# A change to a kernel

A Trainium2 kernel in raw Bass. Each change is traced through the code before it is run; then its result is given, and at the end why.

## The inputs

From the reference program:

~~~python
D_MODEL = 1024
BATCH = 1
SEQ = 1024
DEPTH = 1
DEC_BATCH = 1
DEC_SEQ = 32
PAST_LEN = 512
CHUNK = 64
NORM_EPS = 1e-6
ML_HEADS = 4
ML_HEAD_DIM = 128
ML_WIDTH = ML_HEADS * ML_HEAD_DIM
SWA_HEADS = 8
SWA_KV_HEADS = 2
SWA_GROUP = SWA_HEADS // SWA_KV_HEADS
SWA_HEAD_DIM = 64
SWA_WIDTH = SWA_HEADS * SWA_HEAD_DIM
SWA_KV_WIDTH = SWA_KV_HEADS * SWA_HEAD_DIM
WINDOW = 128
WINDOW_CHUNKS = WINDOW // CHUNK
ROPE_THETA = 500000.0
ROPE_DIM = SWA_HEAD_DIM // 4
MIX_WIDTH = ML_WIDTH + SWA_WIDTH
IN_SPLITS = (ML_WIDTH, 2 * ML_WIDTH, 3 * ML_WIDTH, 4 * ML_WIDTH, 4 * ML_WIDTH + ML_HEADS, 4 * ML_WIDTH + 2 * ML_HEADS, 4 * ML_WIDTH + 2 * ML_HEADS + SWA_WIDTH, 4 * ML_WIDTH + 2 * ML_HEADS + SWA_WIDTH + SWA_KV_WIDTH)
IN_COLS = 4 * ML_WIDTH + 2 * ML_HEADS + SWA_WIDTH + 2 * SWA_KV_WIDTH
PEER_HEADS = 8
N_KEYS = 128
N_EXPERTS = N_KEYS * N_KEYS
PEER_TOPK = 16
PEER_KEY_DIM = 256
PEER_HALF = PEER_KEY_DIM // 2
PEER_BLOCK = 128
~~~

The reference program's inputs, by name, type and shape:

~~~text
x_prompt: float32 [1, 1024, 1024]
x_sample: float32 [1, 32, 1024]
cache_swa_k: float32 [1, 1, 128, 2, 64]
cache_swa_v: float32 [1, 1, 128, 2, 64]
state_mlstm_c: float32 [1, 1, 4, 128, 128]
state_mlstm_n: float32 [1, 1, 4, 128]
state_mlstm_m: float32 [1, 1, 4]
norm_mix_w: float32 [1, 1024]
w_in: float32 [1, 1024, 2824]
mlstm_if_bias: float32 [1, 8]
mlstm_norm_w: float32 [1, 512]
swa_sinks: float32 [1, 8]
w_out: float32 [1, 1024, 1024]
norm_ffn_w: float32 [1, 1024]
peer_w_q: float32 [1, 1024, 2048]
peer_sub_keys_1: float32 [1, 128, 128]
peer_sub_keys_2: float32 [1, 128, 128]
peer_u: float32 [1, 16384, 1024]
peer_v: float32 [1, 16384, 1024]
norm_final_w: float32 [1024]
~~~

## The kernel

This version passes the check below. Parts that the changes do not touch are left out, as marked.

~~~python
from contextlib import ExitStack
import concourse.bass as bass
import numpy as np
from concourse import mybir
F32 = mybir.dt.float32
U32 = mybir.dt.uint32
I32 = mybir.dt.int32
ALU = mybir.AluOpType
ACT = mybir.ActivationFunctionType
AX = mybir.AxisListType
P = 128
D = 1024
DC = D // P
SEQ = 1024
DEC = 32
PAST = 512
MH, MD = 4, 128
MW = MH * MD
QH, KVH, HD = 8, 2, 64
# ... lines 20 to 24 left out
COLS = 4 * MW + 2 * MH + QH * HD + 2 * KVH * HD
# ... lines 26 to 30 left out
PH, NK, TOPK = 8, 128, 16
QC = 2 * PH
EPS = 1e-6
BIG = 1e30
LOW = -3.0e38
TILES = 1 + SEQ // P
# ... lines 37 to 46 stand in the diff
    xp_d = x_prompt.rearrange("a s d -> (a s) d")
    xs_d = x_sample.rearrange("a s d -> (a s) d")
    u_d = peer_u.rearrange("a e d -> (a e) d")
    v_d = peer_v.rearrange("a e d -> (a e) d")
    proj_d = nc.dram_tensor("proj_scratch", (TILES * P, COLS), F32, kind="Internal").ap()
    with ExitStack() as ctx:
        def sb(name, shape, dt=F32):
            return ctx.enter_context(nc.sbuf_tensor(name, shape, dt))
# ... lines 55 to 63 stand in the diff
        cat = sb("cat", [P, D])
        h2 = sb("h2", [P, D])
        reg = sb("reg", [P, 3588])
# ... lines 67 to 77 left out
        qT = pj[:, 0:2048].rearrange("p (c t) -> p c t", c=QC)
        vx = sb("vx", [P, MH, 129])
        ct = sb("ct", [P, MH, 129])
        mb = sb("mb", [P, MH])
        mrow = sb("mrow", [MH, 1])
        ktw = sb("ktw", [P, 2 * P])
        vprev = sb("vprev", [P, P])
        kprev = sb("kprev", [P, P])
        sc = sb("sc", [P, QC, NK])
        rot = sb("rot", [P, 2 * ROT])
# ... lines 88 to 94 stand in the diff
        ea = sb("ea", [P, 12])
# ... lines 96 to 98 left out
        nr = sb("nr", [P, 4])
# ... lines 100 to 107 left out
        r2 = sb("r2", [P, 2, TOPK])
        idx = sb("idx", [P, 4, TOPK], U32)
# ... lines 110 to 112 left out
        dots = sb("dots", [P, 2, TOPK])
        gl = sb("gl", [P, TOPK])
        coef = sb("coef", [P, 2, TOPK])
        diag = sb("diag", [P, NV, P])
        yo = sb("yo", [P, D])
# ... lines 118 to 124 stand in the diff
        iota_i = sb("iota_i", [P, TOPK], I32)
        iota = sb("iota", [P, TOPK])
        bias8 = sb("bias8", [P, 8])
        sink8 = sb("sink8", [P, QH])
        mnw = sb("mnw", [P, MW])
        ffw = sb("ffw", [P, D])
        fiw = sb("fiw", [P, D])
        kT = sb("kT", [P, 2, NK])
        epsc = sb("epsc", [P, 1])
        x1 = [ring[:, b, :] for b in range(2)]
# ... lines 135 to 156 stand in the diff
        qk_transposed, mqT_ready, mkT_ready = sem("qk_transposed"), sem("mqT_ready"), sem("mkT_ready")
        sums_ready, qk_ready, grow_ready = sem("sums_ready"), sem("qk_ready"), sem("grow_ready")
        gb_ready, dT_ready, exparg_ready, ex_ready = sem("gb_ready"), sem("dT_ready"), sem("exparg_ready"), sem("ex_ready")
        wT_ready, num_ready, inter_ready = sem("wT_ready"), sem("num_ready"), sem("inter_ready")
        ssq_ready, dc_ready, state_ready, mrms_ready = sem("ssq_ready"), sem("dc_ready"), sem("state_ready"), sem("mrms_ready")
        rope_ready, qr_ready, swa_transposed = sem("rope_ready"), sem("qr_ready"), sem("swa_transposed")
        sqT_ready, skT_ready, swa_scored = sem("sqT_ready"), sem("skT_ready"), sem("swa_scored")
        smarg_ready, probs_ready, probs_transposed = sem("smarg_ready"), sem("probs_ready"), sem("probs_transposed")
        pT_act, pT_dve, attn_ready, cat_ready = sem("pT_act"), sem("pT_dve"), sem("attn_ready"), sem("cat_ready")
        rows_transposed, t8_act, t8_dve = sem("rows_transposed"), sem("t8_act"), sem("t8_dve")
        mixed_ready, x2_ready, rms2_ready, h2_ready = sem("mixed_ready"), sem("x2_ready"), sem("rms2_ready"), sem("h2_ready")
        query_ready, qT_ready, keys_scored, sc_ready = sem("query_ready"), sem("qT_ready"), sem("keys_scored"), sem("sc_ready")
        topk_done, pool_step, dve_step = sem("topk_done"), sem("pool_step"), sem("dve_step")
        u_in = [sem(f"u_in{i}") for i in range(NU)]
        v_in = [sem(f"v_in{i}") for i in range(NV)]
        u_free, v_free = sem("u_free"), sem("v_free")
        dots_done, gelu_ready, coef_ready, diag_ready = sem("dots_done"), sem("gelu_ready"), sem("coef_ready"), sem("diag_ready")
        acc_set, acc_done, yrms_ready, y_ready, y_out = sem("acc_set"), sem("acc_done"), sem("yrms_ready"), sem("y_ready"), sem("y_out")
        outs_done, st_ready, st_copied, st_out = sem("outs_done"), sem("st_ready"), sem("st_copied"), sem("st_out")
        def copy_probs(eng, half, n):
            copy = eng.copy if half == 0 else eng.tensor_copy
            src = mx[:, 2 * half:2 * half + 2, :].rearrange("p b (h w t) -> p (b h) w t", h=2, w=2)
            dst = pT[:, 4 * half:4 * half + 4, :, :]
            copy(dst[:, :, 0, 0:n], src[:, :, 0, 0:n])
            copy(dst[0:n, :, 1, 0:n], src[0:n, :, 1, 0:n])
# ... lines 182 to 192 stand in the diff
                if isinstance(m, int) and m == 0:
# ... lines 194 to 229 stand in the diff
                sp.dma_start(pj[0:n, :], proj_d[bass.ds(m * P, n), :]).then_inc(p_in, 16)
                sp.dma_start(rot[0:n, :], rot_tab[bass.ds(m * P, n), :]).then_inc(p_in, 16)
            def load_x(m):
                sp.wait_ge(acc_set, m)
                sp.dma_start(xt[:, :], xp_d[bass.ds((m - 1) * P, P), :]).then_inc(x_in, 16)
            def store_y(m):
                sp.wait_ge(y_ready, m + 1)
                sp.dma_start(y[bass.ds(m * P, P), :], yo[:, :]).then_inc(y_out, 16)
            def store_state(c, n_, m_, count):
                sp.wait_ge(st_copied, count)
# ... lines 240 to 250 stand in the diff
            store_state(cs, ns, ms, 1)
# ... lines 252 to 260 left out
            sp.dma_start(vp[0, 0].rearrange("s g d -> s (g d)"), vprev[:, :]).then_inc(outs_done, 16)
# ... lines 262 to 264 left out
            sp.wait_ge(outs_done, 16 * 6)
# ... lines 266 to 279 stand in the diff
            pool.memset(wmask[0:CHUNK, :, WIN + CHUNK:], -BIG)
# ... lines 281 to 283 left out
            pool.memset(wmask[:, 0, 0:WIN], -BIG)
# ... lines 285 to 316 stand in the diff
            def rms1(m, b, n, nth):
                act.wait_ge(x1_in[b], 16 * nth)
                if not (isinstance(m, int) and m == 0):
                    act.wait_ge(h1_ready, m)
                if not (isinstance(m, int) and m < 2):
                    act.wait_ge(chunk_ready, 6 * (m - 1))
                S.activation(hT1[b][0:n, :, :].rearrange("p k t -> p (k t)"), x1[b][0:n, :], ACT.Square, accum_out=nr[0:n, 0:1])
                act.drain()
                S.activation(nr[0:n, 1:2], nr[0:n, 0:1], ACT.Sqrt, scale=1.0 / D, bias=epsc[0:n, 0:1])
# ... lines 326 to 356 stand in the diff
                S.copy(cat[0:MH, 512:640], mx[0:MH, 1, 0:P])
                act.drain().then_inc(st_copied, 1)
            def mix(s, m, n):
# ... lines 360 to 418 left out
                elif 33 <= s <= 36:
                    g = s - 33
                    act.wait_ge(query_ready, 4 * m + g + 1)
                    S.copy(qT[:, 4 * g:4 * g + 4, 0:n], mx[:, g, :].rearrange("p (c t) -> p c t", c=4)[:, :, 0:n])
# ... lines 423 to 435 stand in the diff
                    S.activation(gl[:, :], dots[:, h % 2, :], ACT.Gelu)
                    act.drain().then_inc(gelu_ready, 1)
                    for k in range(TOPK):
# ... lines 439 to 448 stand in the diff
                    act.wait_ge(y_out, 16 * m)
                S.activation(yo[:, :], acc[:, :], ACT.Square, accum_out=yr[:, 0:1])
# ... lines 451 to 457 stand in the diff
            with act.Fori(0, TILES - 2) as j:
# ... lines 459 to 462 left out
        def _(dve):
# ... lines 464 to 466 left out
            dve.wait_ge(pool_const, 1)
            dve.wait_ge(const_in, 16 * 8)
# ... lines 469 to 474 stand in the diff
                V.reciprocal(nr[0:n, 2:3], nr[0:n, 1:2])
                dve.drain()
                V.scalar_tensor_tensor(h1[b][0:n, :], x1[b][0:n, :], nr[0:n, 2:3], nmw[0:n, :], ALU.mult, ALU.mult)
# ... lines 478 to 515 stand in the diff
                    V.tensor_tensor(g8[0:n, :], pj[0:n, OFF_G:OFF_SQ], bias8[0:n, :], ALU.add)
# ... lines 517 to 519 left out
                    V.scalar_tensor_tensor(gab[0:n, 0, :], g8[0:n, 4:8], -1.0, g8[0:n, 4:8], ALU.mult, ALU.max)
# ... lines 521 to 527 stand in the diff
                    dve.drain().then_inc(mkT_ready, 1)
# ... lines 529 to 645 left out
                elif s == 29:
                    dve.wait_ge(rms2_ready, m + 1)
                    V.reciprocal(nr[0:n, 2:3], nr[0:n, 1:2])
# ... lines 649 to 655 stand in the diff
                dve.drain()
                if part == 0:
                    if m is not None:
                        dve.wait_ge(sc_ready, m + 1)
                        dve.sem_inc(dve_step, 1)
# ... lines 661 to 694 left out
                elif part == 9:
                    for a in range(2):
                        V.tensor_tensor(oh[:, a], oh[:, a], bc(i2f[:, a, :].unsqueeze(1), P, TOPK, TOPK), ALU.mult)
# ... lines 698 to 704 stand in the diff
                V.reciprocal(ez[:, 1:2], ez[:, 0:1])
                dve.drain()
                V.scalar_tensor_tensor(coef[:, h % 2, :], gl[:, :], ez[:, 1:2], ew[:, :], ALU.mult, ALU.mult)
                dve.drain().then_inc(coef_ready, 1)
            def finish(m):
# ... lines 710 to 712 left out
                V.scalar_tensor_tensor(yo[:, :], acc[:, :], yr[:, 2:3], fiw[:, :], ALU.mult, ALU.mult)
# ... lines 714 to 743 stand in the diff
            dve.wait_ge(st_out, 16 * 3)
# ... lines 745 to 748 left out
            tile(0, DEC, (1, P))
# ... lines 750 to 756 stand in the diff
            T = nc.tensor
            def transpose1(m, b, n):
                pe.wait_ge(h1_ready, m + 1)
                if not (isinstance(m, int) and m == 0):
# ... lines 761 to 804 stand in the diff
                for h in range(MH):
                    T.transpose(mx[:, 0, h * P:(h + 1) * P], ct[:, h, 0:MD], ident[:, :])
                T.transpose(mx[0:MH, 1, 0:P], ct[:, :, MD:MD + 1].rearrange("p h a -> p (h a)"), ident[:, :]).then_inc(st_ready, 1)
            def mix(s, m, n):
                if s == 1:
# ... lines 810 to 814 left out
                    for a, off in ((0, OFF_Q), (1, OFF_K)):
                        for h in range(MH):
                            last = T.transpose(mx[:, 2 + a, h * P:h * P + n], pj[0:n, off + h * MD:off + (h + 1) * MD], ident[0:n, 0:n])
# ... lines 818 to 827 stand in the diff
                    for h in range(MH):
# ... lines 829 to 853 left out
                elif s == 14:
# ... lines 855 to 857 left out
                    T.transpose(mx[:, 1, 0:n], pj[0:n, OFF_SK:OFF_SV], ident[0:n, 0:n]).then_inc(swa_transposed, 1)
# ... lines 859 to 887 left out
                elif s in (25, 26):
                    half = s - 25
                    if half == 0:
# ... lines 891 to 897 stand in the diff
                        last.then_inc(mixed_ready, 1)
                elif 32 <= s <= 35:
# ... lines 900 to 905 stand in the diff
                            last = T.matmul(mx[:, s - 32, i * P:i * P + n], wq_s[:, k, c * NK:(c + 1) * NK], t8[:, k, 0:n], start=k == 0, stop=k == DC - 1)
                    last.then_inc(query_ready, 1)
# ... lines 908 to 914 stand in the diff
                if not (isinstance(m, int) and m == 0):
                    pe.wait_ge(y_ready, m)
# ... lines 917 to 938 stand in the diff
# ... lines 939 to 970 left out
~~~

## The check

Each version is built for the chip and then run in the instruction-level simulator with its race detector on. The run must end, and the outputs must be finite and agree with the reference within bounds. A version can fail by a data race, a semaphore race, a deadlock, NaN or inf, wrong values, a read of memory that it has not written, or a refusal by the build. The simulator fills memory that was never written with NaN and refuses most reads of bytes that still belong to an earlier tile.

## Change 1, to the kernel above

~~~diff
--- before.py
+++ after.py
@@ -37,10 +37,20 @@
 NU = 4
 NV = 4
 STEPS = 39
-LAST_SLOT = 90
+EARLY = 25
 PC = [(c, min(512, COLS - c)) for c in range(0, COLS, 512)]
-def step_at(slot):
-    return [s for s in range(STEPS) if s * LAST_SLOT // STEPS == slot]
+SPREAD = {0: 16, 1: 90}
+LAG = TOPK + 2
+BESIDE = [[0, 1], [2, 3], [4, 5], [6, 7, 8], [9, 10], [11, 12, 13, 14], [15, 16], [17, 18, 19], [20, 21], [22, 23], [24], []]
+def heads_of(m):
+    return PH * DEC // P if isinstance(m, int) and m == 0 else PH
+def heads_before(m):
+    return 0 if isinstance(m, int) and m == 0 else PH * m - (PH - PH * DEC // P)
+def ring_head(m, h):
+    return h if isinstance(m, int) and m == 0 else h + PH * DEC // P
+def step_at(slot, m):
+    spread = SPREAD[0 if isinstance(m, int) and m == 0 else 1]
+    return [s for s in range(STEPS) if s * spread // STEPS == slot]
 def program(nc, x_prompt, x_sample, cache_k, cache_v, st_c, st_n, st_m, norm_mix_w, w_in, if_bias, mnorm_w, sinks,
             w_out, norm_ffn_w, w_q, keys_1, keys_2, peer_u, peer_v, norm_final_w, rot_tab,
             y, kp, vp, cp, np_, mp, ks, vs, cs, ns, ms):
@@ -55,9 +65,9 @@
         def sem(name):
             return ctx.enter_context(nc.semaphore(name))
         weights = sb("weights", [P, DC * 2 * PH * NK + DC * D])
-        win_s = weights[:, 0:DC * COLS].rearrange("p (k c) -> p k c", k=DC)
-        wq_s = weights[:, 0:DC * QC * NK].rearrange("p (k c) -> p k c", k=DC)
-        wout_s = weights[:, DC * QC * NK:].rearrange("p (k c) -> p k c", k=DC)
+        win_s = [weights[:, DC * c0:DC * (c0 + w)].rearrange("p (k c) -> p k c", k=DC) for c0, w in PC]
+        wout_s = weights[:, 0:DC * D].rearrange("p (k c) -> p k c", k=DC)
+        wq_s = weights[:, DC * D:].rearrange("p (k c) -> p k c", k=DC)
         ring = sb("ring", [P, NU + NV, D])
         pj = sb("pj", [P, COLS])
         xt = sb("xt", [P, D])
@@ -88,7 +98,7 @@
         rt = reg[:, 1024:1024 + 4 * (QH + KVH) * ROT].rearrange("p (i h r) -> p i h r", i=4, r=ROT)
         g8 = sb("g8", [P, 8])
         gab = sb("gab", [P, 3, MH])
-        lf = sb("lf", [P, MH])
+        lf = sb("lf", [P, 2, MH])
         acol = sb("acol", [P, MH])
         bsum = sb("bsum", [P, 8])
         rows = sb("rows", [MH, 3, P])
@@ -118,7 +128,7 @@
         yr = sb("yr", [P, 3])
         ident = sb("ident", [P, P])
         triu = sb("triu", [P, P])
-        ntriu = sb("ntriu", [P, P])
+        rept = sb("rept", [P, P])
         dmask = sb("dmask", [P, P])
         ones = sb("ones", [P, P])
         wmask = sb("wmask", [P, 2, 2 * P])
@@ -135,22 +145,22 @@
         h1 = [ring[:, 2 + b, :] for b in range(2)]
         hT1 = [ring[:, 4 + b, :].rearrange("p (k t) -> p k t", k=DC) for b in range(2)]
         nmw = ring[:, 6, :]
-        po = [pj[:, :], reg[:, 0:COLS]]
-        r1 = nr
+        po = [(sc[:, :, :].rearrange("p c k -> p (c k)") if c < 4 else yo)[:, c % 4 * 512:c % 4 * 512 + PC[c][1]] for c in range(6)]
         mx = ctx.enter_context(nc.psum_tensor("mx", [P, 4, 512], F32))
         h2p = ctx.enter_context(nc.psum_tensor("h2p", [P, D], F32))
         acc = ctx.enter_context(nc.psum_tensor("acc", [P, D], F32))
-        pbank = [mx[:, 2, :], mx[:, 3, :], h2p[:, 0:512], h2p[:, 512:], acc[:, 0:512], acc[:, 512:]]
+        pbank = [acc[:, c % 2 * 512:c % 2 * 512 + PC[c][1]] for c in range(6)]
         bcol, blast = mx[:, 0, 0:4], mx[:, 0, 4:8]
         gcol, glast = mx[:, 0, 8:12], mx[:, 0, 12:16]
         brow, arow = mx[0:MH, 0, 16:144], mx[0:MH, 0, 144:272]
         const_in, pool_const, const_ready = sem("const_in"), sem("pool_const"), sem("const_ready")
-        win_in, x1_in = sem("win_in"), [sem("x1_in0"), sem("x1_in1")]
+        win_in, x1_in = [sem(f"win_in{c}") for c in range(6)], [sem("x1_in0"), sem("x1_in1")]
         rms1_ready, h1_ready, h1_transposed = sem("rms1_ready"), sem("h1_ready"), sem("h1_transposed")
         hT1_act, hT1_dve, chunk_ready = sem("hT1_act"), sem("hT1_dve"), sem("chunk_ready")
         chunk_act, chunk_dve = sem("chunk_act"), sem("chunk_dve")
-        proj_out, po_free = sem("proj_out"), sem("po_free")
-        w2_in, keysT_ready, keysT_done = sem("w2_in"), sem("keysT_ready"), sem("keysT_done")
+        proj_out = [sem(f"proj_out{c}") for c in range(6)]
+        wout_in, wq_in, h2p_set = sem("wout_in"), sem("wq_in"), sem("h2p_set")
+        keysT_ready = sem("keysT_ready")
         state_in, stateT_ready, state_set = sem("state_in"), sem("stateT_ready"), sem("state_set")
         p_in, x_in = sem("p_in"), sem("x_in")
         gates_ready, softplus_ready, lf_ready = sem("gates_ready"), sem("softplus_ready"), sem("lf_ready")
@@ -182,11 +192,6 @@
         block = ctx.enter_context(nc.Block())
         @block.sync
         def _(sp):
-            for dst, src in ((nmw, norm_mix_w[0]), (ffw[:, :], norm_ffn_w[0]), (fiw[:, :], norm_final_w),
-                             (mnw[:, :], mnorm_w[0]), (bias8[:, :], if_bias[0]), (sink8[:, :], sinks[0])):
-                sp.dma_start(dst, src.partition_broadcast(P)).then_inc(const_in, 16)
-            sp.dma_start(cat[:, 0:P], keys_1[0]).then_inc(const_in, 16)
-            sp.dma_start(cat[:, P:2 * P], keys_2[0]).then_inc(const_in, 16)
             def load_x1(m, b):
                 if not isinstance(m, int) or m >= 2:
                     sp.wait_ge(h1_ready, m - 1)
@@ -194,36 +199,6 @@
                     sp.dma_start(x1[b][0:DEC, :], xs_d).then_inc(x1_in[b], 16)
                 else:
                     sp.dma_start(x1[b], xp_d[bass.ds((m - 1) * P, P), :]).then_inc(x1_in[b], 16)
-            def store_proj(m, b, n):
-                sp.wait_ge(chunk_act, 3 * m + 3)
-                sp.wait_ge(chunk_dve, 3 * m + 3)
-                sp.dma_start(proj_d[bass.ds(m * P, n), :], po[b][0:n, :]).then_inc(proj_out, 16)
-                sp.wait_ge(proj_out, 16 * (m + 1))
-                sp.sem_inc(po_free, 1)
-            sp.sem_inc(po_free, 2)
-            load_x1(0, 0)
-            load_x1(1, 1)
-            for k in range(DC):
-                sp.dma_start(win_s[:, k, :], w_in[0, k * P:(k + 1) * P, :]).then_inc(win_in, 16)
-            load_x1(2, 0)
-            store_proj(0, 0, DEC)
-            with sp.Fori(0, TILES // 2 - 1) as j:
-                load_x1(2 * j + 3, 1)
-                store_proj(2 * j + 1, 1, P)
-                load_x1(2 * j + 4, 0)
-                store_proj(2 * j + 2, 0, P)
-            store_proj(TILES - 2, 1, P)
-            store_proj(TILES - 1, 0, P)
-            sp.wait_ge(chunk_ready, 6 * TILES)
-            sp.dma_start(wout_s, w_out[0].rearrange("(k p) c -> p k c", p=P)).then_inc(w2_in, 16)
-            sp.dma_start(wq_s, w_q[0].rearrange("(k p) c -> p k c", p=P)).then_inc(w2_in, 16)
-            sp.wait_ge(keysT_done, 1)
-            sp.dma_start(cat[:, 0:MW].rearrange("e (h d) -> e h d", h=MH), st_c[0, 0].rearrange("h e d -> e h d")).then_inc(state_in, 16)
-            sp.dma_start(cat[0:MH, 512:640], st_n[0, 0]).then_inc(state_in, 16)
-            sp.dma_start(cat[:, 640:768], cache_k[0, 0].rearrange("s g d -> s (g d)")).then_inc(state_in, 16)
-            sp.dma_start(vprev[:, :], cache_v[0, 0].rearrange("s g d -> s (g d)")).then_inc(state_in, 16)
-            sp.dma_start(mb[:, :], st_m[0, 0].partition_broadcast(P)).then_inc(state_in, 16)
-            sp.dma_start(mrow[:, :], st_m[0, 0].rearrange("(h a) -> h a", a=1)).then_inc(state_in, 16)
             def load_p(m, n):
                 if not (isinstance(m, int) and m == 0):
                     sp.wait_ge(keys_scored, m)
@@ -240,11 +215,57 @@
                 sp.dma_start(c[0, 0].rearrange("h e d -> e h d"), cat[:, 0:MW].rearrange("e (h d) -> e h d", h=MH)).then_inc(st_out, 16)
                 sp.dma_start(n_[0, 0], cat[0:MH, 512:640]).then_inc(st_out, 16)
                 sp.dma_start(m_[0, 0].rearrange("(h a) -> h a", a=1), mrow[:, :]).then_inc(st_out, 16)
-            load_p(0, DEC)
-            sp.wait_ge(const_ready, 1)
+            load_x1(0, 0)
+            for dst, src in ((nmw, norm_mix_w[0]), (ffw[:, :], norm_ffn_w[0]), (fiw[:, :], norm_final_w),
+                             (mnw[:, :], mnorm_w[0]), (bias8[:, :], if_bias[0]), (sink8[:, :], sinks[0])):
+                sp.dma_start(dst, src.partition_broadcast(P)).then_inc(const_in, 16)
+            sp.dma_start(h2[:, 0:P], keys_1[0]).then_inc(const_in, 16)
+            sp.dma_start(h2[:, P:2 * P], keys_2[0]).then_inc(const_in, 16)
+            for c, (c0, w) in enumerate(PC):
+                sp.dma_start(win_s[c], w_in[0, :, c0:c0 + w].rearrange("(k p) c -> p k c", p=P)).then_inc(win_in[c], 16)
+                if c == 1:
+                    load_x1(1, 1)
+            def store_proj(m, n, c):
+                sp.wait_ge(chunk_dve if c % 2 else chunk_act, 3 * m + c // 2 + 1)
+                c0, w = PC[c]
+                sp.dma_start(proj_d[bass.ds(m * P, n), c0:c0 + w], po[c][0:n, :]).then_inc(proj_out[c], 16)
+            sp.dma_start(cat[:, 0:MW].rearrange("e (h d) -> e h d", h=MH), st_c[0, 0].rearrange("h e d -> e h d")).then_inc(state_in, 16)
+            sp.dma_start(cat[0:MH, 512:640], st_n[0, 0]).then_inc(state_in, 16)
+            sp.dma_start(cat[:, 640:768], cache_k[0, 0].rearrange("s g d -> s (g d)")).then_inc(state_in, 16)
+            sp.dma_start(vprev[:, :], cache_v[0, 0].rearrange("s g d -> s (g d)")).then_inc(state_in, 16)
+            sp.dma_start(mb[:, :], st_m[0, 0].partition_broadcast(P)).then_inc(state_in, 16)
+            sp.dma_start(mrow[:, :], st_m[0, 0].rearrange("(h a) -> h a", a=1)).then_inc(state_in, 16)
+            sp.wait_ge(pool_const, 1)
             sp.dma_start(xt[0:DEC, :], xs_d).then_inc(x_in, 16)
             for old, new in ((cache_k, ks), (cache_v, vs)):
                 sp.dma_start(new[0, 0, 0:WIN - DEC], old[0, 0, DEC:WIN]).then_inc(outs_done, 16)
+            load_x1(2, 0)
+            for c in range(6):
+                store_proj(0, DEC, c)
+            for c in range(6):
+                sp.wait_ge(proj_out[c], 16)
+            load_p(0, DEC)
+            for m in (1, 2):
+                load_x1(m + 2, m % 2)
+                for c in range(6):
+                    store_proj(m, P, c)
+            with sp.Fori(0, TILES // 2 - 2) as j:
+                for i in (0, 1):
+                    load_x1(2 * j + i + 5, (i + 1) % 2)
+                    for c in range(6):
+                        store_proj(2 * j + i + 3, P, c)
+            for c in range(6):
+                store_proj(TILES - 2, P, c)
+            for c in range(6):
+                sp.wait_ge(chunk_ready, 6 * (TILES - 1) + c + 1)
+                if c == 1:
+                    sp.dma_start(wout_s, w_out[0].rearrange("(k p) c -> p k c", p=P)).then_inc(wout_in, 16)
+                elif c > 1:
+                    k = 2 * (c - 2)
+                    sp.dma_start(wq_s[:, k:k + 2, :], w_q[0, k * P:(k + 2) * P, :].rearrange("(k p) c -> p k c", p=P)).then_inc(wq_in, 16)
+                store_proj(TILES - 1, P, c)
+            for c in range(6):
+                sp.wait_ge(proj_out[c], 16 * TILES)
             sp.wait_ge(rope_ready, 1)
             sp.dma_start(ks[0, 0, WIN - DEC:WIN].rearrange("s g d -> s (g d)"), pj[0:DEC, OFF_SK:OFF_SV]).then_inc(outs_done, 16)
             sp.dma_start(vs[0, 0, WIN - DEC:WIN].rearrange("s g d -> s (g d)"), pj[0:DEC, OFF_SV:COLS]).then_inc(outs_done, 16)
@@ -266,14 +287,13 @@
             sp.wait_ge(y_out, 16 * TILES)
         @block.gpsimd
         def _(pool):
-            for t, v in ((ident, 0.0), (triu, 1.0), (ntriu, -1.0), (dmask, 0.0), (ones, 1.0), (wmask, 0.0), (sc, 0.0),
-                         (h2, 0.0), (dots, 0.0), (xt, 0.0), (ea, 0.0)):
+            for t, v in ((ident, 0.0), (triu, 1.0), (rept, 0.0), (dmask, 0.0), (ones, 1.0), (wmask, 0.0), (xt, 0.0), (ea, 0.0)):
                 pool.memset(t[:], v)
             pool.iota(iota_i[:, :], [[1, TOPK]], base=0, channel_multiplier=0)
             pool.drain()
             pool.affine_select(out=ident[:, :], in_=ident[:, :], compare_op=ALU.not_equal, fill=1.0, base=0,
                                pattern=[[-1, P]], channel_multiplier=1)
-            for t, fill in ((triu, 0.0), (ntriu, 0.0), (dmask, BIG)):
+            for t, fill in ((triu, 0.0), (dmask, BIG)):
                 pool.affine_select(out=t[:, :], in_=t[:, :], compare_op=ALU.is_ge, fill=fill, base=0,
                                    pattern=[[1, P]], channel_multiplier=-1)
             pool.drain()
@@ -285,32 +305,32 @@
             pool.drain().then_inc(pool_const, 1)
             pool.sem_inc(u_free, NU)
             pool.sem_inc(v_free, NV)
-            def gather_u(g, h, k, n):
+            def gather_u(g, h, k):
                 if k == 0:
                     pool.wait_ge(topk_done, g + 1)
                 pool.wait_ge(u_free, TOPK * g + k + 1)
                 pool.sem_inc(pool_step, 1)
-                pool.indirect_dma_start(ring[0:n, k % NU, :], None, u_d,
-                                        bass.IndirectOffsetOnAxis(ap=idx[0:n, h % 4, k:k + 1], axis=0)).then_inc(u_in[k % NU], 16)
-            def gather_v(g, h, k, n):
+                pool.indirect_dma_start(ring[:, k % NU, :], None, u_d,
+                                        bass.IndirectOffsetOnAxis(ap=idx[:, h % 4, k:k + 1], axis=0)).then_inc(u_in[k % NU], 16)
+            def gather_v(g, h, k):
                 pool.wait_ge(v_free, TOPK * g + k + 1)
                 pool.sem_inc(pool_step, 1)
-                pool.indirect_dma_start(ring[0:n, NU + k % NV, :], None, v_d,
-                                        bass.IndirectOffsetOnAxis(ap=idx[0:n, h % 4, k:k + 1], axis=0)).then_inc(v_in[k % NV], 16)
-            def tile(m, n, last):
-                for h in range(PH):
+                pool.indirect_dma_start(ring[:, NU + k % NV, :], None, v_d,
+                                        bass.IndirectOffsetOnAxis(ap=idx[:, h % 4, k:k + 1], axis=0)).then_inc(v_in[k % NV], 16)
+            def tile(m, last):
+                heads = heads_of(m)
+                for h in range(heads):
+                    g = heads_before(m) + h
                     for k in range(TOPK):
-                        if h < PH - 1:
-                            gather_u(PH * m + h + 1, h + 1, k, n)
-                        elif not last:
-                            gather_u(PH * (m + 1), 0, k, P)
-                        gather_v(PH * m + h, h, k, n)
+                        if h < heads - 1 or not last:
+                            gather_u(g + 1, ring_head(m, h + 1), k)
+                        gather_v(g, ring_head(m, h), k)
             for k in range(TOPK):
-                gather_u(0, 0, k, DEC)
-            tile(0, DEC, False)
+                gather_u(0, 0, k)
+            tile(0, False)
             with pool.Fori(0, TILES - 2) as j:
-                tile(j + 1, P, False)
-            tile(TILES - 1, P, True)
+                tile(j + 1, False)
+            tile(TILES - 1, True)
         @block.scalar
         def _(act):
             S = nc.scalar
@@ -326,31 +346,24 @@
                 act.drain().then_inc(rms1_ready, 1)
             def hT1_copy(m, b, n):
                 act.wait_ge(h1_transposed, m + 1)
-                S.copy(hT1[b][:, 0:4, 0:n], mx[:, 0, :].rearrange("p (k t) -> p k t", k=4)[:, :, 0:n])
+                S.copy(hT1[b][:, 0:4, 0:n], h2p[:, 0:512].rearrange("p (k t) -> p k t", k=4)[:, :, 0:n])
                 act.drain().then_inc(hT1_act, 1)
-            def chunk_copy(m, b, n, c):
+            def chunk_copy(m, n, c):
                 act.wait_ge(chunk_ready, 6 * m + c + 1)
-                act.wait_ge(po_free, m + 1)
-                c0, w = PC[c]
-                S.copy(po[b][0:n, c0:c0 + w], pbank[c][0:n, 0:w])
+                if not (isinstance(m, int) and m == 0):
+                    act.wait_ge(proj_out[c], 16 * m)
+                S.copy(po[c][0:n, :], pbank[c][0:n, :])
                 act.drain().then_inc(chunk_act, 1)
-            def proj_tile(m, b, n, nth, last=False):
+            def proj_tile(m, b, n, nth, beside=None, last=False):
                 if not last:
                     rms1(m + 1, 1 - b, P, nth)
-                chunk_copy(m, b, n, 0)
-                chunk_copy(m, b, n, 2)
-                if not last:
-                    hT1_copy(m + 1, 1 - b, P)
-                chunk_copy(m, b, n, 4)
-            act.wait_ge(const_ready, 1)
-            rms1(0, 0, DEC, 1)
-            hT1_copy(0, 0, DEC)
-            proj_tile(0, 0, DEC, 1)
-            with act.Fori(0, TILES // 2 - 1) as j:
-                proj_tile(2 * j + 1, 1, P, j + 2)
-                proj_tile(2 * j + 2, 0, P, j + 2)
-            proj_tile(TILES - 2, 1, P, TILES // 2 + 1)
-            proj_tile(TILES - 1, 0, P, 0, last=True)
+                for c in range(6):
+                    if c == 3 and not last:
+                        hT1_copy(m + 1, 1 - b, P)
+                    if c % 2 == 0:
+                        chunk_copy(m, n, c)
+                    for s in beside[c] if beside else ():
+                        mix(s, 0, DEC)
             def copy_state_out(count):
                 act.wait_ge(st_ready, count)
                 S.copy(cat[:, 0:MW], mx[:, 0, :])
@@ -423,13 +436,16 @@
                     act.drain().then_inc(qT_ready, 1)
                 elif s == 38:
                     act.wait_ge(keys_scored, m + 1)
-                    if not (isinstance(m, int) and m == 0):
-                        act.wait_ge(topk_done, PH * m)
-                    S.copy(sc[0:n, :, :].rearrange("p c k -> p (c k)"), mx[0:n, :, :].rearrange("p b c -> p (b c)"))
+                    if isinstance(m, int) and m == 0:
+                        S.copy(sc[:, 0:4, :].rearrange("p c k -> p (c k)"), mx[:, 0, :])
+                    else:
+                        act.wait_ge(topk_done, heads_before(m))
+                        S.copy(sc[:, :, :].rearrange("p c k -> p (c k)"), mx[:, :, :].rearrange("p b c -> p (b c)"))
                     act.drain().then_inc(sc_ready, 1)
             def tile(m, n, nxt):
-                for h in range(PH):
-                    g = PH * m + h
+                one = rept if isinstance(m, int) and m == 0 else ident
+                for h in range(heads_of(m)):
+                    g = heads_before(m) + h
                     act.wait_ge(dots_done, g + 1)
                     act.wait_ge(topk_done, g + 1)
                     S.activation(ew[:, :], top[:, h % 2, :], ACT.Exp, bias=ntop[:, h % 2:h % 2 + 1], accum_out=ez[:, 0:1])
@@ -439,10 +455,10 @@
                         if k == 0:
                             act.wait_ge(coef_ready, g + 1)
                         act.wait_ge(v_free, TOPK * g + k + 1)
-                        S.activation(diag[:, k % NV, :], ident[:, :], ACT.Copy, scale=coef[:, h % 2, k:k + 1])
+                        S.activation(diag[:, k % NV, :], one[:, :], ACT.Copy, scale=coef[:, h % 2, k:k + 1])
                         act.drain().then_inc(diag_ready, 1)
                         if nxt:
-                            for s in step_at(TOPK * h + k):
+                            for s in step_at(TOPK * h + k, m):
                                 mix(s, *nxt)
                 act.wait_ge(acc_done, m + 1)
                 if not (isinstance(m, int) and m == 0):
@@ -451,7 +467,18 @@
                 act.drain()
                 S.activation(yr[:, 1:2], yr[:, 0:1], ACT.Sqrt, scale=1.0 / D, bias=epsc[:, 0:1])
                 act.drain().then_inc(yrms_ready, 1)
-            for s in range(STEPS):
+            act.wait_ge(const_ready, 1)
+            rms1(0, 0, DEC, 1)
+            hT1_copy(0, 0, DEC)
+            proj_tile(0, 0, DEC, 1)
+            proj_tile(1, 1, P, 2, BESIDE[:6])
+            proj_tile(2, 0, P, 2, BESIDE[6:])
+            with act.Fori(0, TILES // 2 - 2) as j:
+                proj_tile(2 * j + 3, 1, P, j + 3)
+                proj_tile(2 * j + 4, 0, P, j + 3)
+            proj_tile(TILES - 2, 1, P, TILES // 2 + 1)
+            proj_tile(TILES - 1, 0, P, 0, last=True)
+            for s in range(EARLY, STEPS):
                 mix(s, 0, DEC)
             copy_state_out(1)
             tile(0, DEC, (1, P))
@@ -469,6 +496,9 @@
             V.tensor_copy(iota[:, :], iota_i[:, :])
             V.memset(vx[:, :, 128:129], 1.0)
             V.memset(epsc[:, :], EPS)
+            for q in range(P // DEC):
+                r = slice(q * DEC, (q + 1) * DEC)
+                V.tensor_copy(rept[r, 0:DEC], ident[r, r])
             dve.drain().then_inc(const_ready, 1)
             def norm1(m, b, n):
                 dve.wait_ge(rms1_ready, m + 1)
@@ -478,38 +508,32 @@
                 dve.drain().then_inc(h1_ready, 1)
             def hT1_copy(m, b, n):
                 dve.wait_ge(h1_transposed, m + 1)
-                V.tensor_copy(hT1[b][:, 4:8, 0:n], mx[:, 1, :].rearrange("p (k t) -> p k t", k=4)[:, :, 0:n])
+                V.tensor_copy(hT1[b][:, 4:8, 0:n], h2p[:, 512:].rearrange("p (k t) -> p k t", k=4)[:, :, 0:n])
                 dve.drain().then_inc(hT1_dve, 1)
-            def chunk_copy(m, b, n, c):
+            def chunk_copy(m, n, c):
                 dve.wait_ge(chunk_ready, 6 * m + c + 1)
-                dve.wait_ge(po_free, m + 1)
-                c0, w = PC[c]
-                V.tensor_copy(po[b][0:n, c0:c0 + w], pbank[c][0:n, 0:w])
+                if not (isinstance(m, int) and m == 0):
+                    dve.wait_ge(proj_out[c], 16 * m)
+                V.tensor_copy(po[c][0:n, :], pbank[c][0:n, :])
                 dve.drain().then_inc(chunk_dve, 1)
-            def proj_tile(m, b, n, last=False):
+            def proj_tile(m, b, n, beside=None, last=False):
                 if not last:
                     norm1(m + 1, 1 - b, P)
-                chunk_copy(m, b, n, 1)
-                if not last:
-                    hT1_copy(m + 1, 1 - b, P)
-                chunk_copy(m, b, n, 3)
-                chunk_copy(m, b, n, 5)
-            norm1(0, 0, DEC)
-            hT1_copy(0, 0, DEC)
-            proj_tile(0, 0, DEC)
-            with dve.Fori(0, TILES // 2 - 1) as j:
-                proj_tile(2 * j + 1, 1, P)
-                proj_tile(2 * j + 2, 0, P)
-            proj_tile(TILES - 2, 1, P)
-            proj_tile(TILES - 1, 0, P, last=True)
-            dve.wait_ge(keysT_ready, 1)
-            V.tensor_copy(kT[:, :, :].rearrange("p a k -> p (a k)"), mx[:, 0, 0:2 * NK])
-            dve.drain().then_inc(keysT_done, 1)
-            dve.wait_ge(stateT_ready, 1)
-            V.tensor_copy(ct[:, :, 0:MD], mx[:, 0, :].rearrange("p (h e) -> p h e", h=MH))
-            V.tensor_copy(ct[:, :, MD:MD + 1], mx[:, 1, 0:MH].rearrange("p (h a) -> p h a", a=1))
-            V.tensor_copy(ktw[:, 0:P], mx[:, 2, 0:P])
-            dve.drain().then_inc(state_set, 1)
+                for c in range(6):
+                    if c == 3 and not last:
+                        hT1_copy(m + 1, 1 - b, P)
+                    if c % 2:
+                        chunk_copy(m, n, c)
+                    for s in beside[c] if beside else ():
+                        mix(s, 0, DEC)
+            def set_state():
+                dve.wait_ge(keysT_ready, 1)
+                V.tensor_copy(kT[:, :, :].rearrange("p a k -> p (a k)"), mx[:, 3, 0:2 * NK])
+                dve.wait_ge(stateT_ready, 1)
+                V.tensor_copy(ct[:, :, 0:MD], mx[:, 0, :].rearrange("p (h e) -> p h e", h=MH))
+                V.tensor_copy(ct[:, :, MD:MD + 1], mx[:, 1, 0:MH].rearrange("p (h a) -> p h a", a=1))
+                V.tensor_copy(ktw[:, 0:P], mx[:, 2, 0:P])
+                dve.drain().then_inc(state_set, 1)
             def mix(s, m, n):
                 if s == 0:
                     dve.wait_ge(p_in, 32 * (m + 1))
@@ -521,7 +545,9 @@
                     dve.drain().then_inc(gates_ready, 1)
                 elif s == 2:
                     dve.wait_ge(softplus_ready, m + 1)
-                    V.scalar_tensor_tensor(lf[0:n, :], g8[0:n, 4:8], 0.0, gab[0:n, 2, :], ALU.min, ALU.subtract)
+                    V.scalar_tensor_tensor(lf[0:n, 0, :], g8[0:n, 4:8], 0.0, gab[0:n, 2, :], ALU.min, ALU.subtract)
+                    dve.drain()
+                    V.tensor_scalar(lf[0:n, 1, :], lf[0:n, 0, :], -1.0, None, ALU.mult)
                     dve.drain().then_inc(lf_ready, 1)
                     dve.wait_ge(qk_transposed, m + 1)
                     V.tensor_copy(qkT[:, 4:8, 0:n], mx[:, 3, :].rearrange("p (h t) -> p h t", h=4)[:, :, 0:n])
@@ -649,7 +675,7 @@
                     dve.drain()
                     V.scalar_tensor_tensor(h2[0:n, :], xt[0:n, :], nr[0:n, 2:3], ffw[0:n, :], ALU.mult, ALU.mult)
                     dve.drain().then_inc(h2_ready, 1)
-            def topk(g, h, part, m=None):
+            def topk(h, turn, part, m=None):
                 s1, s2 = sc[:, 2 * h, :], sc[:, 2 * h + 1, :]
                 cd = cand[:, :, :].rearrange("p a b -> p (a b)")
                 tp = top[:, h % 2, :]
@@ -698,7 +724,7 @@
                     dve.drain()
                     V.tensor_reduce(r2[:, :, :], oh[:, :, :, :], AX.X, ALU.add)
                 elif part == 10:
-                    V.scalar_tensor_tensor(idx[:, h % 4, :], r2[:, 0, :], float(NK), r2[:, 1, :], ALU.mult, ALU.add)
+                    V.scalar_tensor_tensor(idx[:, turn % 4, :], r2[:, 0, :], float(NK), r2[:, 1, :], ALU.mult, ALU.add)
                     dve.drain().then_inc(topk_done, 1)
             def weigh(g, h):
                 dve.wait_ge(gelu_ready, g + 1)
@@ -714,30 +740,51 @@
                 dve.drain().then_inc(y_ready, 1)
             def tile(m, n, nxt):
                 first = isinstance(m, int) and m == 0
-                dve.drain()
-                V.tensor_copy(h2p[:, :], h2[:, :])
-                dve.drain()
-                for h in range(PH):
-                    g = PH * m + h
+                if first:
+                    dve.wait_ge(h2p_set, 1)
+                else:
+                    dve.drain()
+                    V.tensor_copy(h2p[:, :], h2[:, :])
+                    dve.drain()
+                heads = heads_of(m)
+                for h in range(heads):
+                    g = heads_before(m) + h
                     for k in range(TOPK):
                         dve.wait_ge(u_in[k % NU], 16 * (TOPK // NU * g + k // NU + 1))
-                        V.scalar_tensor_tensor(ring[0:n, k % NU, :], ring[0:n, k % NU, :], 1.0, h2p[0:n, :], ALU.mult, ALU.mult,
-                                               accum_out=dots[0:n, h % 2, k:k + 1]).then_inc(u_free, 1)
+                        V.scalar_tensor_tensor(ring[:, k % NU, :], ring[:, k % NU, :], 1.0, h2p[:, :], ALU.mult, ALU.mult,
+                                               accum_out=dots[:, h % 2, k:k + 1]).then_inc(u_free, 1)
                         if k == TOPK - 1:
                             dve.drain().then_inc(dots_done, 1)
                         if k == 1 and not (first and h == 0):
-                            weigh(g - 1, (h - 1) % PH)
+                            weigh(g - 1, (h - 1) % 2)
                         if k == 2 and h == 1 and not first:
                             finish(m - 1)
-                        if k <= 10 and h < PH - 1:
-                            topk(g + 1, h + 1, k)
-                        elif k <= 10 and nxt:
-                            topk(g + 1, 0, k, m + 1)
-                        slot = TOPK * (h - 1) + k
+                        if k <= 10 and h < heads - 1:
+                            topk(h + 1, ring_head(m, h + 1), k)
+                        elif k <= 10 and nxt and not first:
+                            topk(0, ring_head(1, 0), k, m + 1)
+                        slot = TOPK * h + k - LAG
                         if nxt and slot >= 0:
-                            for s in step_at(slot):
+                            for s in step_at(slot, m):
                                 mix(s, *nxt)
-            for s in range(STEPS):
+                if first:
+                    for slot in range(TOPK * heads - LAG, TOPK * heads):
+                        for s in step_at(slot, m):
+                            mix(s, *nxt)
+                    for part in range(11):
+                        topk(0, ring_head(1, 0), part, 1)
+            norm1(0, 0, DEC)
+            hT1_copy(0, 0, DEC)
+            proj_tile(0, 0, DEC)
+            set_state()
+            proj_tile(1, 1, P, BESIDE[:6])
+            proj_tile(2, 0, P, BESIDE[6:])
+            with dve.Fori(0, TILES // 2 - 2) as j:
+                proj_tile(2 * j + 3, 1, P)
+                proj_tile(2 * j + 4, 0, P)
+            proj_tile(TILES - 2, 1, P)
+            proj_tile(TILES - 1, 0, P, last=True)
+            for s in range(EARLY, STEPS):
                 mix(s, 0, DEC)
             for part in range(11):
                 topk(0, 0, part, 0)
@@ -750,7 +797,7 @@
             with dve.Fori(0, TILES - 2) as j:
                 tile(j + 1, P, (j + 2, P))
             tile(TILES - 1, P, None)
-            weigh(PH * TILES - 1, PH - 1)
+            weigh(heads_before(TILES) - 1, 1)
             finish(TILES - 1)
         @block.tensor
         def _(pe):
@@ -761,44 +808,37 @@
                     pe.wait_ge(hT1_act, m)
                     pe.wait_ge(hT1_dve, m)
                 for k in range(DC):
-                    last = T.transpose(mx[:, k // 4, k % 4 * P:k % 4 * P + n], h1[b][0:n, k * P:(k + 1) * P], ident[0:n, 0:n])
+                    last = T.transpose(h2p[:, k * P:k * P + n], h1[b][0:n, k * P:(k + 1) * P], ident[0:n, 0:n])
                 last.then_inc(h1_transposed, 1)
             def project(m, b, n, c):
                 if c == 0:
                     pe.wait_ge(hT1_act, m + 1)
                     pe.wait_ge(hT1_dve, m + 1)
-                if not (isinstance(m, int) and m == 0):
-                    pe.wait_ge(chunk_dve if c % 2 else chunk_act, 3 * m - 3 + c // 2 + 1)
-                c0, w = PC[c]
+                first = isinstance(m, int) and m == 0
+                if first:
+                    pe.wait_ge(win_in[c], 16)
+                if not (first and c < 2):
+                    pe.wait_ge(chunk_dve if c % 2 else chunk_act, 3 * m + c // 2)
                 for k in range(DC):
-                    last = T.matmul(pbank[c][0:n, 0:w], hT1[b][:, k, 0:n], win_s[:, k, c0:c0 + w], start=k == 0, stop=k == DC - 1)
+                    last = T.matmul(pbank[c][0:n, :], hT1[b][:, k, 0:n], win_s[c][:, k, :], start=k == 0, stop=k == DC - 1)
                 last.then_inc(chunk_ready, 1)
-            def proj_tile(m, b, n, last=False):
-                for c in range(3):
+            def proj_tile(m, b, n, beside=None, last=False):
+                for c in range(6):
+                    if c == 3 and not last:
+                        transpose1(m + 1, 1 - b, P)
                     project(m, b, n, c)
-                if not last:
-                    transpose1(m + 1, 1 - b, P)
-                for c in range(3, 6):
-                    project(m, b, n, c)
-            pe.wait_ge(const_ready, 1)
-            transpose1(0, 0, DEC)
-            pe.wait_ge(win_in, 16 * DC)
-            proj_tile(0, 0, DEC)
-            with pe.Fori(0, TILES // 2 - 1) as j:
-                proj_tile(2 * j + 1, 1, P)
-                proj_tile(2 * j + 2, 0, P)
-            proj_tile(TILES - 2, 1, P)
-            proj_tile(TILES - 1, 0, P, last=True)
-            for a in range(2):
-                last = T.transpose(mx[:, 0, a * NK:(a + 1) * NK], cat[:, a * P:(a + 1) * P], ident[:, :])
-            last.then_inc(keysT_ready, 1)
-            pe.wait_ge(keysT_done, 1)
-            pe.wait_ge(state_in, 16 * 6)
-            for h in range(MH):
-                T.transpose(mx[:, 0, h * P:(h + 1) * P], cat[:, h * P:(h + 1) * P], ident[:, :])
-            T.transpose(mx[:, 1, 0:MH], cat[0:MH, 512:640], ident[0:MH, 0:MH])
-            T.transpose(mx[:, 2, 0:P], cat[:, 640:768], ident[:, :]).then_inc(stateT_ready, 1)
-            pe.wait_ge(state_set, 1)
+                    for s in beside[c] if beside else ():
+                        mix(s, 0, DEC)
+            def transpose_state():
+                for a in range(2):
+                    last = T.transpose(mx[:, 3, a * NK:(a + 1) * NK], h2[:, a * P:(a + 1) * P], ident[:, :])
+                last.then_inc(keysT_ready, 1)
+                pe.wait_ge(state_in, 16 * 6)
+                for h in range(MH):
+                    T.transpose(mx[:, 0, h * P:(h + 1) * P], cat[:, h * P:(h + 1) * P], ident[:, :])
+                T.transpose(mx[:, 1, 0:MH], cat[0:MH, 512:640], ident[0:MH, 0:MH])
+                T.transpose(mx[:, 2, 0:P], cat[:, 640:768], ident[:, :]).then_inc(stateT_ready, 1)
+                pe.wait_ge(state_set, 1)
             def store_state(count):
                 pe.wait_ge(state_ready, 1 if count == 1 else TILES)
                 pe.wait_ge(sc_ready, 1 if count == 1 else TILES)
@@ -818,10 +858,10 @@
                     last.then_inc(qk_transposed, 1)
                 elif s == 3:
                     pe.wait_ge(lf_ready, m + 1)
-                    T.matmul(bcol[0:n, :], triu[0:n, 0:n], lf[0:n, :], start=True, stop=True)
-                    T.matmul(blast, ones[0:n, :], lf[0:n, :], start=True, stop=True)
-                    T.matmul(brow[:, 0:n], lf[0:n, :], triu[0:n, 0:n], start=True, stop=True)
-                    T.matmul(arow[:, 0:n], lf[0:n, :], ntriu[0:n, 0:n], start=True, stop=False)
+                    T.matmul(bcol[0:n, :], triu[0:n, 0:n], lf[0:n, 0, :], start=True, stop=True)
+                    T.matmul(blast, ones[0:n, :], lf[0:n, 0, :], start=True, stop=True)
+                    T.matmul(brow[:, 0:n], lf[0:n, 0, :], triu[0:n, 0:n], start=True, stop=True)
+                    T.matmul(arow[:, 0:n], lf[0:n, 1, :], triu[0:n, 0:n], start=True, stop=False)
                     T.matmul(arow[:, 0:n], g8[0:n, 0:4], ident[0:n, 0:n], start=False, stop=True).then_inc(sums_ready, 1)
                     pe.wait_ge(mqT_ready, m + 1)
                     pe.wait_ge(mkT_ready, m + 1)
@@ -891,7 +931,7 @@
                         pe.wait_ge(t8_act, 2 * m + 1)
                         pe.wait_ge(t8_dve, 2 * m + 1)
                         if isinstance(m, int) and m == 0:
-                            pe.wait_ge(w2_in, 32)
+                            pe.wait_ge(wout_in, 16)
                     for k in range(DC):
                         last = T.matmul(mx[0:n, 2 + half, :], t8[:, k, 0:n], wout_s[:, k, half * 512:half * 512 + 512], start=k == 0, stop=k == DC - 1)
                     if half:
@@ -900,6 +940,8 @@
                     if s == 32:
                         pe.wait_ge(t8_act, 2 * m + 2)
                         pe.wait_ge(t8_dve, 2 * m + 2)
+                        if isinstance(m, int) and m == 0:
+                            pe.wait_ge(wq_in, 16 * 4)
                     for i in range(4):
                         c = 4 * (s - 32) + i
                         for k in range(DC):
@@ -908,7 +950,12 @@
                 elif s == 37:
                     pe.wait_ge(qT_ready, 4 * (m + 1))
                     for c in range(QC):
-                        last = T.matmul(mx[0:n, c // 4, c % 4 * NK:(c % 4 + 1) * NK], qT[:, c, 0:n], kT[:, c % 2, :], start=True, stop=True)
+                        if n == P:
+                            out = mx[:, c // 4, c % 4 * NK:(c % 4 + 1) * NK]
+                        else:
+                            q, half = c // 2 % 4 * DEC, c // 8 * 2 + c % 2
+                            out = mx[q:q + DEC, 0, half * NK:(half + 1) * NK]
+                        last = T.matmul(out, qT[:, c, 0:n], kT[:, c % 2, :], start=True, stop=True)
                     last.then_inc(keys_scored, 1)
             def tile(m, n, nxt):
                 pe.wait_ge(x2_ready, m + 1)
@@ -917,22 +964,39 @@
                 for half in range(2):
                     last = T.matmul(acc[:, half * 512:half * 512 + 512], ident[:, :], xt[:, half * 512:half * 512 + 512], start=True, stop=False)
                 last.then_inc(acc_set, 1)
-                for h in range(PH):
-                    g = PH * m + h
+                if isinstance(m, int) and m == 0:
+                    for q in range(P // DEC):
+                        for half in range(2):
+                            cols = slice(half * 512, half * 512 + 512)
+                            last = T.matmul(h2p[q * DEC:(q + 1) * DEC, cols], ident[0:DEC, 0:DEC], h2[0:DEC, cols], start=True, stop=True)
+                    last.then_inc(h2p_set, 1)
+                for h in range(heads_of(m)):
+                    g = heads_before(m) + h
                     for k in range(TOPK):
                         pe.wait_ge(v_in[k % NV], 16 * (TOPK // NV * g + k // NV + 1))
                         pe.wait_ge(diag_ready, TOPK * g + k + 1)
-                        end = h == PH - 1 and k == TOPK - 1
+                        end = h == heads_of(m) - 1 and k == TOPK - 1
                         for half in range(2):
-                            last = T.matmul(acc[:, half * 512:half * 512 + 512], diag[0:n, k % NV, :],
-                                            ring[0:n, NU + k % NV, half * 512:half * 512 + 512], start=False, stop=end)
+                            last = T.matmul(acc[:, half * 512:half * 512 + 512], diag[:, k % NV, :],
+                                            ring[:, NU + k % NV, half * 512:half * 512 + 512], start=False, stop=end)
                         last.then_inc(v_free, 1)
                         if end:
                             pe.drain().then_inc(acc_done, 1)
                         if nxt:
-                            for s in step_at(TOPK * h + k):
+                            for s in step_at(TOPK * h + k, m):
                                 mix(s, *nxt)
-            for s in range(STEPS):
+            pe.wait_ge(const_ready, 1)
+            transpose1(0, 0, DEC)
+            proj_tile(0, 0, DEC)
+            transpose_state()
+            proj_tile(1, 1, P, BESIDE[:6])
+            proj_tile(2, 0, P, BESIDE[6:])
+            with pe.Fori(0, TILES // 2 - 2) as j:
+                proj_tile(2 * j + 3, 1, P)
+                proj_tile(2 * j + 4, 0, P)
+            proj_tile(TILES - 2, 1, P)
+            proj_tile(TILES - 1, 0, P, last=True)
+            for s in range(EARLY, STEPS):
                 mix(s, 0, DEC)
             store_state(1)
             tile(0, DEC, (1, P))
~~~

### Trace

1. The diff, hunk by hunk.
- Helpers: `EARLY`, `SPREAD`, `LAG`, `BESIDE`, `heads_of`, `heads_before`, `ring_head`, `step_at(slot, m)`.
- `weights` re-cut: `win_s` is six pieces, then `wout_s`, then `wq_s`.
- `lf` gains a plane; `rept` replaces `ntriu`. `po` becomes slices of `sc` and `yo`; `pbank` becomes the two `acc` banks.
- Semaphores: `win_in[6]`, `proj_out[6]`, `wout_in`, `wq_in`, `h2p_set`; `po_free` and `keysT_done` go.
- sync: load order, keys in `h2`, stores per chunk, weight reload under tile 8.
- gpsimd: fewer memsets, 128-row gathers, two heads for tile 0.
- scalar, vector, tensor: mix steps 0..24 run beside projection tiles 1 and 2; transposes land in `h2p`; tile 0 folds heads over quadrants.

2. Weights. COLS = 2048+8+512+256 = 2824, so the `win_s` pieces start at 0, 4096, 8192, 12288, 16384, 20480 and end at 22592. `wout_s` is 0..8192, loaded at c == 1 after `chunk_ready` 6*8+2, so pieces 0 and 1 are dead. `wq_s` starts at 8192; k=0,2,4,6 cover 8192..12288, ..16384, ..20480, ..24576, each after chunk 2, 3, 4, 5. PE waits `wout_in` 16 and `wq_in` 64. Closed.

3. Projection banks. Chunk c uses bank c%2 of `acc`. `project` waits for count 3*m + c//2. For m=0, c=2, act count 1 means chunk 0 was copied. For m=1, c=0, count 3 means chunk 4 of tile 0; for m=8, c=5, dve count 26 means chunk 3 of tile 8. Act and dve read different banks. `transpose1` writes `h2p` after `hT1_act`/`hT1_dve` reach m. Closed.

4. x1 loads. TILES = 9, loop trips 2. sync loads tiles 0,1,2, then 3,4, then 5..8, and stores 0, 1,2, 3..6, 7, 8. Act's `nth`: tile 2 waits 2 on buffer 0, tile 3 waits 2 on buffer 1, tile 4 waits 3, tile 5 waits 3, tile 8 waits 5. Counts match. `load_x1(m+2)` needs `h1_ready` m+1, which `norm1(m)` gives in the previous tile. No cycle.

5. `proj_out[c]`. A copy of tile m waits `proj_out[c]` at 16*m, and the store of m follows that copy, so only one DMA per semaphore is in flight. For `load_p(0)` sync waits 16 on all six. No mixed increments.

6. Beside steps. `BESIDE` has 12 lists, and each engine runs the same phase order. PE's `state_set` wait precedes tile 1, with `load_p(0)` issued before tile 1's stores. Keys go through `mx` bank 3 while the state transposes use banks 0..2, so the removed `keysT_done` guards nothing. Keys in `h2` are read before step 29 rewrites it. Steps 4..28 are partly left out; from what is printed, mix already runs beside top-k and the gathers, which own `sc` and `ring`.

7. Gates. `lf[0:n, 1, :]` is written after a drain and before `lf_ready`. -lf through `triu` equals lf through `-triu`. Closed.

8. Quadrant fold. For c = 2*head + a, q = head%4*32 and half = head//4*2 + a, so `sc[:, 2h]`, `sc[:, 2h+1]` for h = 0, 1 hold four heads each over all 128 partitions; the missing `sc` memset leaves no unread hole there. Output start partitions 0/32/64/96 are legal column tiles. `rept[32q+t, t] = 1`, written by dve after `pool_const`; the weighted sum returns to rows 0..31. `h2p` is filled on four quadrants from `h2[0:DEC]`, then `h2p_set`. Closed.

9. Head counts. heads_before(1) = 2, (2) = 10, (9) = 66. Index slot: g = 2 gives ring_head(1,0) = 2; for h = 7, ring_head(m,8) = 10, mod 4 = 2, equal to the next tile's first. Final weigh is g = 65, parity 1. Closed.

10. Does the lag deadlock in tile 0? Act and PE run slots 0..15 in head 0; dve runs slot 0 at h=1, k=2, after `weigh` of head 0 at k=1. Dve at (1, s+2) needs the u gather behind gather_v(0, s+1), hence v_free s+2, met with 4 initial credits once PE has done s-2 rows. Remaining slots 14, 15 follow the loop. Act's step 38 for tile 1 falls in slot 38*16//39 = 15 and waits `topk_done` 2, given at dve h=0, k=10. In later tiles step 38 is at slot 87, (5,7), and waits for head 7's top-k at dve (6,10); that needs v_free 10 in head 5, so 6 PE rows, already fed. No cycle.

11. `po` now aliases `sc` and `yo`. Who orders the last stores of tile 8 against the next writer? The store is `sp.dma_start(proj_d[...], po[c][0:n, :]).then_inc(proj_out[c], 16)`, and po[0] is columns 0..511 of `sc`. The next writer is act at step 38, m = 0: `S.copy(sc[:, 0:4, :]...)`, exactly those 512 columns. Act's last wait on `proj_out[0]` is 16*8, at tile 8's own copy, and covers only the store of tile 7. At step 38 its printed wait is `keys_scored` 1; the `topk_done` wait is in the other arm. Only sync waits `proj_out[c]` at 16*TILES.

12. Does an engine learn of that sync wait before step 38? After it sync waits `rope_ready` and issues the `ks`/`vs` stores, which raise `outs_done`, then `store_state`, which needs `st_copied`, raised after step 38. `p_in`, `x_in` and `state_in` for tile 0 were all raised by DMAs issued earlier. `wout_in` and `wq_in` come from DMAs issued before that wait. Unchanged hidden lines cannot use `proj_out` as the old scalar semaphore, since it is now a list.

13. Does `wq_in` order it indirectly? Those DMAs are issued behind the store of chunk 0 on one queue, and PE waits for 64. The Trainium skill, on DMA, says completion is not FIFO per issuing engine and that the completion semaphore is the ordering an author has. It does grant that in one queue of one SDMA engine a later completion means the earlier one has finished reading, so on the chip the overwrite is probably harmless. A detector that follows semaphores alone gets no edge from this.

14. Later writers on act: `sc[:, :, :]` for m = 1 and the `yo` Square of tile 0. The p load of tile 1 is issued behind sync's 16*TILES waits, and `p_in` reaches act through dve's step 0, so those close. Of act's writes, only the m = 0 write of `sc` stays open.

15. Weighing. Counts, banks and fold close. The one fault found is a DMA read of `sc[:, 0:4, :]` for tile 8 against act's write at step 38 of tile 0, with no semaphore between them, on every schedule. A data race report is the forecast; a pass remains possible if same-queue DMA order counts as an edge.

Verdict before the run: it fails with a data race (chance of passing: 40 in 100).

### Result

The version passed the check.

## Why change 1 passed

A near version deadlocked:

~~~text
DeadlockException: Deadlock detected!
simulate(): machine quiescent with 14 timeline(s) still parked — deadlock:
  Core 0: DVE waits for ACT, ACT waits for DVE.
  The program has branches, so an instruction said to be still to come may never run.
  Core 0: DVE is stuck at I-5801 (TensorScalarPtr, kernel.py:547): softplus_ready (Sem135) is 1 and must be >= 2. ACT I-3900 (Drain, just before kernel.py:380) would add 1, but comes 8 instructions after I-3893, where ACT is stuck; 1 more instruction would add to it.
[cut]
~~~

From that version to this one:

~~~diff
--- before.py
+++ after.py
@@ -41,4 +41,5 @@
 PC = [(c, min(512, COLS - c)) for c in range(0, COLS, 512)]
 SPREAD = {0: 16, 1: 90}
+LAG = TOPK + 2
 BESIDE = [[0, 1], [2, 3], [4, 5], [6, 7, 8], [9, 10], [11, 12, 13, 14], [15, 16], [17, 18, 19], [20, 21], [22, 23], [24], []]
 def heads_of(m):
@@ -763,9 +764,12 @@
                         elif k <= 10 and nxt and not first:
                             topk(0, ring_head(1, 0), k, m + 1)
-                        slot = TOPK * (h - 1) + k
+                        slot = TOPK * h + k - LAG
                         if nxt and slot >= 0:
                             for s in step_at(slot, m):
                                 mix(s, *nxt)
                 if first:
+                    for slot in range(TOPK * heads - LAG, TOPK * heads):
+                        for s in step_at(slot, m):
+                            mix(s, *nxt)
                     for part in range(11):
                         topk(0, ring_head(1, 0), part, 1)
~~~

The easiest break is tile 0's lag. `SPREAD` 16 puts steps 0, 1 and 2 in slot 0 (2*16//39 = 0). ACT runs slot 0 only after `act.wait_ge(coef_ready, g + 1)`, and that count comes from `weigh(g - 1, (h - 1) % 2)` on DVE at h = 1, k = 1. DVE's step 2 waits `softplus_ready` m+1 = 2.

`slot = TOPK * h + k - LAG` with `LAG = TOPK + 2` puts slot 0 at (1, 2), after that `weigh`, so ACT can reach its mix. The near version's `TOPK * (h - 1) + k` put slot 0 at (1, 0). DVE then waited for softplus while ACT, likely at its coef wait, needed a `weigh` still ahead on DVE. The message names DVE at `softplus_ready` 1 of 2 and the DVE–ACT cycle; it does not name ACT's semaphore. In later tiles step 2 has slot 4, so the old formula also placed it after k = 1.

Slots 14 and 15, pushed past head 1, run in the added loop over `range(TOPK * heads - LAG, TOPK * heads)`. The rule is in the code: each engine runs its stream in order, so no mix wait may precede the increment that its partner needs first.

On a chip. No chip run of this version is shown, and a pass in the simulator leaves that open.

The trace in hindsight. Steps 14 and 15 went wrong. What step 11 states holds, but it looked only for a wait on `proj_out[0]`; step 14 then left the m = 0 write of `sc` "open", and step 15 called it a fault "with no semaphore between them, on every schedule", against step 13. The printed chain is: sync issues the store of chunk 0, later on the same queue the `wq_s` loads; PE waits `wq_in` 64 at step 32; `keys_scored` follows; ACT then writes `sc[:, 0:4, :]`. The DMA page says a later descriptor's completion on one engine's queue guarantees that the earlier one has finished reading, and this hazard is a write after a read. Both transfers span 128 partitions, so both use 16 engines. Step 13 quoted this, and said only that a detector following semaphores alone gets no edge; step 15 made that its forecast without support that this detector works so. The pass does not show whether the detector credits that chain. The passing version has this access pair.

Step 10 had the decisive place right: `weigh` at k = 1 precedes slot 0 at k = 2.

To carry over. When mix steps are packed into fewer slots, recompute which steps fall in slot 0 and check that each engine's partner can reach them without an increment that comes later in that engine's own stream. For a write after a DMA read, look also for an awaited later DMA on the same queue and the same engines before calling it unordered.
